# A change to a kernel

A Trainium2 kernel in raw Bass. Each change is traced through the code before it is run; then its result is given, and at the end why.

## The inputs

From the reference program:

~~~python
D_MODEL = 1024
BATCH = 1
SEQ = 512
DEPTH = 1
GRID_W = 64
CTX_LEN = 256
MIX_WIDTH = D_MODEL // 2
HEAD_DIM = 64
GQA_HEADS = MIX_WIDTH // HEAD_DIM
GQA_KV_HEADS = GQA_HEADS // 4
NA_HEADS = MIX_WIDTH // HEAD_DIM
NA_WIN_ROWS = 8
NA_WIN_COLS = 16
FOURIER_WIDTH = MIX_WIDTH
FOURIER_GROUPS = 4
FOURIER_GROUP_DIM = FOURIER_WIDTH // FOURIER_GROUPS
CONV_WIDTH = MIX_WIDTH
CONV_KERNEL = 31
N_BRANCHES = 4
N_EXPERTS = 16
N_EXPERT_GROUPS = 4
EXPERTS_PER_GROUP = N_EXPERTS // N_EXPERT_GROUPS
TOP_K = 2
EXPERT_FF = D_MODEL // 2
Q_BLOCK = 128
ROPE_THETA = 10000.0
EPS = 1e-6
ATTN_SCALE = HEAD_DIM ** -0.5
GQA_Q_WIDTH = GQA_HEADS * HEAD_DIM
GQA_KV_WIDTH = GQA_KV_HEADS * HEAD_DIM
NA_WIDTH = NA_HEADS * HEAD_DIM
PROJ_SIZES = (GQA_Q_WIDTH, GQA_KV_WIDTH, GQA_KV_WIDTH, NA_WIDTH, NA_WIDTH, NA_WIDTH,
              FOURIER_WIDTH, 2 * CONV_WIDTH, N_BRANCHES * D_MODEL)
PROJ_SPLITS = tuple(int(v) for v in np.cumsum(PROJ_SIZES)[:-1])
DEPTH_2 = 2
RET_HEADS = 4
def setup_inputs(seed=0):
    out = dict(first_inputs(seed))
    for name, value in second_inputs(seed + 1).items():
        if name != "x":
            out[name + "_2"] = value
    return out
def setup_inputs(seed=0):
    import zlib
    import numpy as np
    out = dict(_drawn_inputs(seed))
    spreads = {}
    factors = {'norm1_g': 3.274,
     'q_norm_g': 8.0,
     'k_norm_g': 8.0,
     'na_rpb': 8.0,
     'conv_b': 3.572,
     'conv_norm_g': 5.69,
     'attn_norm_w_2': 2.677,
     'ret_norm_w_2': 6.888,
     'dsa_kv_norm_w_2': 8.0,
     'final_norm_w_2': 2.669}
    for name, (base, spread) in spreads.items():
        noise = np.random.default_rng([zlib.crc32(name.encode()), seed]).standard_normal(out[name].shape)
        drawn = base * np.exp(spread * noise) if base else spread * noise
        out[name] = jnp.asarray(drawn.astype(out[name].dtype))
    for name, factor in factors.items():
        out[name] = (out[name] * factor).astype(out[name].dtype)
    return out
~~~

## The kernel

This version passes the check below. Parts that the changes do not touch are left out, as marked.

~~~python
from contextlib import ExitStack
import concourse.bass as bass
from concourse import mybir
import numpy as np
F32 = mybir.dt.float32
F32R = mybir.dt.float32r
I32 = mybir.dt.int32
ALU = mybir.AluOpType
ACT = mybir.ActivationFunctionType
AX = mybir.AxisListType
P = 128
D = 1024
S = 512
C = 256
HD = 64
NK = D // P
NT = S // P
NC = C // P
UN = 512
UK = UN // P
SCALE = HD ** -0.5
EPS = 1e-6
# ... lines 23 to 28 left out
NHEADS = 16
KEYS = S + C
NSEL = 128
TAKEN = -3.0e38
BIG_E = 1.0e30
WIN = 127
# ... lines 35 to 42 left out
class Tally:
# ... lines 44 to 46 left out
    def at(self, name, k=1):
        v = self.n.get(name, 0) + k
        for i, adds in self.frames:
            if adds.get(name, 0):
                v = i * adds[name] + v
        return v
    def next(self, name, k=1):
        v = self.at(name, k)
        self.skip(name, k)
        return v
    def skip(self, name, k=1):
        self.n[name] = self.n.get(name, 0) + k
    def loop(self, count, body):
        key = (self.key, self.loops)
        self.loops += 1
        before = dict(self.n)
# ... lines 63 to 70 left out
class Sems(dict):
    def __init__(self, nc, ctx):
        super().__init__()
        self.nc, self.ctx = nc, ctx
    def __missing__(self, name):
        self[name] = self.ctx.enter_context(self.nc.semaphore(name))
# ... lines 77 to 84 stand in the diff
        n += 16 * k if b == s else 0
        if name == upto:
            break
    return n
def program(nc, t, out, turns, only_first=False):
    ctx = ExitStack()
    with ctx:
        def sb(name, shape, dt=F32):
            return ctx.enter_context(nc.sbuf_tensor(name, shape, dt))
        def flat(ap):
            return ap.rearrange("p a b -> p (a b)")
        sems = Sems(nc, ctx)
        X = sb("X", [P, NT, D])
        BIG = sb("BIG", [P, NT * D])
# ... lines 99 to 101 left out
        WH = [sb(f"WH{i}", [P, UK, UN], F32R) for i in range(2)]
        WL = [sb(f"WL{i}", [P, UK, UN], F32R) for i in range(2)]
        ST = [sb(f"ST{i}", [P, UK, S]) for i in range(2)]
        G = sb("G", [P, NK, S])
        Z = sb("Z", [P, 4, S + 2 * PADT])
        F = sb("F", [P, 2, 512])
        AT = sb("AT", [P, 3 * KEYS])
        QS = [sb(f"QS{i}", [P, S]) for i in range(2)]
        KS = [sb(f"KS{i}", [P, KEYS]) for i in range(2)]
        VS = [sb(f"VS{i}", [P, KEYS // P, HD]) for i in range(2)]
        ES = [sb(f"ES{i}", [P, 14, 64]) for i in range(2)]
# ... lines 113 to 121 left out
        RNW = sb("RNW", [P, 256])
# ... lines 123 to 125 left out
        SM = sb("SM", [P, 4, 32])
# ... lines 127 to 132 left out
        BK = [BKP[:, i * 512:(i + 1) * 512] for i in range(4)]
        SC = ctx.enter_context(nc.psum_tensor("SCP", [P, 1024], F32))
        TP = ctx.enter_context(nc.psum_tensor("TPP", [P, 1024], F32))
        OB = [BK[0][:, 0:HD], BK[1][:, 0:HD]]
        OT = [BK[0][s * HD:(s + 1) * HD, :] for s in range(2)]
        SCS = [SC[:, :], BKP[:, 1024:2048]]
        qT_d = nc.dram_tensor("qT_scratch", (NHEADS, HD, S), F32).ap()
        kT_d = nc.dram_tensor("kT_scratch", (NHEADS, HD, KEYS), F32).ap()
        v_d = nc.dram_tensor("v_scratch", (NHEADS, KEYS, HD), F32).ap()
        yT_d = nc.dram_tensor("yT_scratch", (512, S), F32).ap()
        gate_d = nc.dram_tensor("gate_scratch", (4 * NK, P, S), F32).ap()
        rpb_d = nc.dram_tensor("rpb_scratch", (8 * 15, 64, WIN), F32).ap()
        xg_d = nc.dram_tensor("xg_scratch", (NTILE * SLOTS, D), F32).ap()
        y_d = nc.dram_tensor("y_scratch", (NTILE * SLOTS, D), F32).ap()
        XN = BIG[:].rearrange("p (t d) -> p t d", t=NT)
        BV = BIG[:].rearrange("p (k s) -> p k s", k=NK)
        cH = flat(aH[:]).rearrange("p (k s) -> p k s", k=NK)
        cL = flat(aL[:]).rearrange("p (k s) -> p k s", k=NK)
        CTX = [flat(ST[i][:])[:, 0:D] for i in range(2)]
        CTN = flat(G[:])[:, 0:2 * D].rearrange("p (t d) -> p t d", t=2)
# ... lines 153 to 166 stand in the diff
        VR = F[0:V_ALL, 0, 0:P]
        CWR = F[0:NTAP, 1, :]
        WR = Z[:, 0, 0:NK * NEXP].rearrange("p (k e) -> p k e", k=NK)
        RPB = Z[0:120, 1, 0:WIN]
        RC = flat(ES[1][:])[:, 0:256].rearrange("p (t d) -> p t d", t=NT)
        RS = flat(ES[1][:])[:, 256:512].rearrange("p (t d) -> p t d", t=NT)
        GQ, GK = flat(ES[1][:])[:, 512:576], flat(ES[1][:])[:, 576:640]
        KNW = flat(ES[1][:])[:, 512:640]
# ... lines 175 to 183 left out
        XB = flat(ES[0][:])[:, 0:S]
        UKW, UVW = flat(ES[0][:])[:, 0:256], flat(ES[0][:])[:, 256:512]
        CU, CT = G[:, 0:4, :], G[:, 4:8, :]
        ZF = flat(Z[:])
# ... lines 188 to 191 left out
        CKT, KIT = ZF[:, 0:512], ZF[:, 512:1024]
        SG = ZF[:, 1024:2048].rearrange("p (t c) -> p t c", t=NT)
        SEL, QI = G[:, 0:4, :], G[:, 4:8, :]
        IX = [SEL[:, tt, 0:(tt + 1) * P] for tt in range(NT)]
        RP = TM
# ... lines 197 to 224 left out
        BANKS = [f"bank_free{j}" for j in range(4)]
        @block.sync
        def _(sp):
            T = Tally(sp, turns, "sp", {})
            slot = [0]
            def unit(src, n=UN, paused=False):
                s = slot[0]
                slot[0] ^= 1
                sp.wait_ge(sems["w_lo"], T.next("w_lo"))
                if paused:
                    sp.sem_inc(sems["paused"], 1)
                sp.dma_start(W[s][:, :, 0:n], src.rearrange("(k p) n -> p k n", p=P)).then_inc(sems[f"w_landed{s}"], 16)
            def blk(w, col, n=UN, paused=False):
                for r in range(2):
                    unit(w[r * UN:(r + 1) * UN, bass.ds(col, n)], n, paused)
            def load(dst, src, name):
                sp.dma_start(dst, src).then_inc(sems[name], 16)
            def row(ap, n):
                return ap.rearrange("(o n) -> o n", o=1).to_broadcast([P, n])
            def pick(ap, l):
                return ap[bass.ds(l, 1)].rearrange("a k n -> (a k) n")
# ... lines 246 to 288 left out
            sp.wait_ge(sems["st_filled1"], 4)
# ... lines 290 to 296 left out
                sp.sem_inc(sems["paused"], 1)
                gate_unit(u, col)
            def heads(count, base, nk, bias=None, before=None, gates=None):
                def qk(h, s):
                    for r in range(2):
                        load(QS[s][r * HD:(r + 1) * HD, :], pick(qT_d, h), f"qk_landed{s}")
                        load(KS[s][r * HD:(r + 1) * HD, 0:nk], pick(kT_d, h)[:, 0:nk], f"qk_landed{s}")
# ... lines 304 to 314 left out
                def later(i):
# ... lines 316 to 319 left out
                        sp.sem_inc(sems["paused"], 1)
# ... lines 321 to 323 left out
                    for s in range(2):
                        if bias is None:
                            T.skip("head_nm", NT)
                        else:
                            sp.wait_ge(sems["head_nm"], T.next("head_nm", NT))
                            sp.sem_inc(sems["paused"], 1)
                            bias(i * 2 + (2 + s), s)
                        sp.wait_ge(sems["head_oe"], T.next("head_oe"))
                        sp.sem_inc(sems["paused"], 1)
                        values(i * 2 + (base + 2 + s), s)
                T.loop(count // 2 - 1, later)
                if gates is not None and base == 0:
                    for u in range(2):
                        next_gates(u, gates + 2048 + 256 * u)
                T.skip("head_lo", 2)
# ... lines 339 to 359 stand in the diff
                        sp.wait_ge(sems[f"st_written{b}"], T.next(f"st_written{b}", stored(STORES_2, b)))
                        sp.sem_inc(sems["paused"], 1)
                sp.wait_ge(sems["ret_oe"], T.next("ret_oe", NT))
                sp.sem_inc(sems["paused"], 1)
                if s == 0:
                    load(XB, t["k_dilbias"], "xb_landed")
            for s in range(2):
                sp.wait_ge(sems[f"st_written{s}"], T.at(f"st_written{s}", stored(STORES_1, s, "nv" if s else "kv")))
# ... lines 368 to 370 left out
            sp.wait_ge(sems["rpb_stored"], T.at("rpb_stored", 16 * 8))
            def na_bias(h, s):
                if isinstance(h, int) and h == 0:
                    sp.wait_ge(sems["xg_zeroed"], T.next("xg_zeroed", 16 * NTILE))
                for rr in range(2):
                    src = bass.AP(rpb_d.tensor, h * (15 * 64 * WIN) + ((1 - rr) * 64 * WIN + 63),
# ... lines 377 to 391 left out
            sp.wait_ge(sems["st_written0"], T.next("st_written0", stored(STORES_1, 0)))
# ... lines 393 to 406 left out
            def experts_weights():
# ... lines 408 to 417 left out
                for m, (n, p) in enumerate(UNITS):
# ... lines 419 to 425 left out
                    if p < 4:
                        src = pick(t["w_expert_gu"][0], e)[p * 256:(p + 1) * 256, :]
                    else:
                        src = pick(t["w_expert_down"][0], e)[(p - 4) * 256:(p - 3) * 256, :]
# ... lines 430 to 443 left out
            def layer(l):
                w2 = pick(t["w_in_2"], l)
                blk(w2, 1408)
                sp.wait_ge(sems["es_free"], T.next("es_free"))
                sp.sem_inc(sems["paused"], 1)
                load(TC, t["k_retc"], "lay_landed")
                load(TS, t["k_rets"], "lay_landed")
                load(UKW, pick(t["dsa_w_uk_2"], l), "lay_landed")
                load(UVW, pick(t["dsa_w_uv_2"], l), "lay_landed")
# ... lines 453 to 464 stand in the diff
                blk(wo, UN)
                def chunk(c):
                    blk(pick(t["w_up_2"], l), c * UN)
                    for hf in range(2):
                        unit(t["w_down_2"][bass.ds(l, 1), bass.ds(c * UN, UN), hf * UN:(hf + 1) * UN]
                             .rearrange("a k n -> (a k) n"))
                sp.sem_inc(sems["paused"], 1)
# ... lines 472 to 475 left out
            for i in range(NT):
                sp.wait_ge(sems["out_ready"], T.next("out_ready"))
                sp.dma_start(out[0, i * P:(i + 1) * P, :], XN[:, i, :]).then_inc(sems["out_written"], 16)
            sp.wait_ge(sems["out_written"], T.next("out_written", 16 * NT))
        @block.gpsimd
        def _(pool):
# ... lines 482 to 488 left out
            def store(seq, name, dmas):
                s = [b for n, b, _ in seq if n == name][0]
                assert len(dmas) == [k for n, _, k in seq if n == name][0], name
                pool.wait_ge(sems[f"st_filled{s}"], T.next(f"st_filled{s}"))
                pool.sem_inc(sems["paused"], 1)
                for dst, src in dmas:
                    pool.dma_start(dst, src).then_inc(sems[f"st_written{s}"], 16)
            def qk(dst, s, b0=0, nb=4):
                return [(dst[2 * b:2 * b + 2].rearrange("h d s -> (h d) s"), STB[s][:, b0 + b, 0:dst.shape[2]])
                        for b in range(nb)]
            def vv(dst, s, nt):
                nh = dst.shape[0]
                return [(dst[:, i * P:(i + 1) * P, :].rearrange("h p d -> p h d"),
                         ST[s][:, i, 0:nh * HD].rearrange("p (h d) -> p h d", h=nh)) for i in range(nt)]
# ... lines 503 to 526 left out
            for i in range(NT):
                pool.wait_ge(sems["h2_ready"], i + 1)
                for k in range(2):
                    pool.indirect_dma_start(xg_d, bass.IndirectOffsetOnAxis(ap=SLOT[:, 2 * i + k:2 * i + k + 1], axis=0),
                                            XN[:, i, :], None).then_inc(sems["xg_written"], 16)
            pool.wait_ge(sems["y_stored0"], 16 * ((NTILE + 1) // 2))
            pool.wait_ge(sems["y_stored1"], 16 * (NTILE // 2))
            for i in range(NT):
                for k, dst in enumerate((XN, Y2)):
                    pool.indirect_dma_start(dst[:, i, :], None, y_d,
# ... lines 537 to 547 stand in the diff
                T.loop(2, layer)
            for s in range(2 if only_first else 3):
                pool.wait_ge(sems[f"st_written{s}"],
                             stored(STORES_1, s) + (0 if only_first else 2 * stored(STORES_2, s)))
# ... lines 552 to 554 left out
        def _(pe):
# ... lines 556 to 585 left out
            def blk(act, form, n=UN, nj=4, ready=None):
                unit(act, 0, form, n, True, False, nj, ready)
                unit(act, 4, form, n, False, True, nj, ready)
            def turn(name, src, nt, nk):
                for k in range(nk):
                    if k >= 2:
                        pe.wait_ge(sems[name + "_free"], T.next(name + "_free"))
                    for i in range(nt):
                        c0 = (k % 2) * 512 + i * P
                        mm = pe.transpose(TP[:, c0:c0 + P], src(i, k), IDN[:])
                    mm.then_inc(sems[name + "_tr"], 1)
                pe.wait_ge(sems[name + "_free"], T.next(name + "_free", min(2, nk)))
# ... lines 598 to 631 left out
            pe.wait_ge(sems["tm_ready"], T.next("tm_ready"))
# ... lines 633 to 636 left out
            pe.wait_ge(sems["tm_ready"], T.next("tm_ready"))
# ... lines 638 to 640 left out
            pe.wait_ge(sems["tm_ready"], T.next("tm_ready"))
# ... lines 642 to 662 left out
            def gates(n):
                u, j, half = n // 4, n % 4 // 2, n % 2
# ... lines 665 to 675 left out
            def attend(count, loads, keys, PTB, read, beside=None):
                chunks = lambda n: range(0, keys(n % NT), 512)
                def scores(n):
# ... lines 679 to 681 left out
                    nk = keys(tt)
                    for c0 in range(0, nk, 512):
                        c1 = min(nk, c0 + 512)
# ... lines 685 to 691 stand in the diff
                    pe.wait_ge(sems["head_pn"], T.next("head_pn"))
                    for c, c0 in enumerate(chunks(n)):
                        pe.wait_ge(sems["head_ptc"], T.next("head_ptc:free"))
                        bank = (n if len(chunks(n)) == 1 else c) % 2 * 512
                        for k0 in range(c0, min(c0 + 512, keys(n % NT)), P):
                            mm = pe.transpose(TP[:, bank + k0 - c0:bank + k0 - c0 + P], PR[n % 2][:, k0:k0 + P], IDN[:])
                        mm.then_inc(sems["head_pt"], 1)
                def values(s):
# ... lines 700 to 702 left out
                    pe.wait_ge(sems[f"head_landed{s}"], T.next(f"head_landed{s}", 16 * loads))
# ... lines 704 to 728 left out
                pe.sem_inc(sems["paused"], 1)
# ... lines 730 to 844 left out
            def layer(l):
                pe.wait_ge(sems["norm_xn"], T.next("norm_xn", NT))
                turn("norm", cols_of(XN), NT, NK)
                at = iter([(n, 1 + n // 8, n % 8) for n in range(24)])
                def index():
                    n, tt, ih = next(at)
                    nk = (tt + 1) * P
                    if n >= 2:
                        pe.wait_ge(sems["ix_act"], T.next("ix_act"))
                    p0 = (ih % 2) * HD
                    pe.matmul(SC[:, (n % 2) * 512:(n % 2) * 512 + nk],
                              QI[p0:p0 + HD, ih // 2, tt * P:(tt + 1) * P], KIT[p0:p0 + HD, 0:nk],
                              start=True, stop=True).then_inc(sems["ix_pe"], 1)
                def indexed(u):
                    def go(j):
                        index()
# ... lines 861 to 915 stand in the diff
                turn("norm", cols_of(XN), NT, 2)
                pe.wait_ge(sems["norm_lo"], T.next("norm_lo", 2))
# ... lines 918 to 926 left out
                pe.sem_inc(sems["paused"], 1)
# ... lines 928 to 931 left out
        def _(act):
# ... lines 933 to 941 left out
            def unit(evac=None, more=True):
                if more:
                    hi()
                T.skip("gemm_done:out", 4)
                if evac is not None:
                    T.skip("gemm_done:out", -4)
                    evac()
                    T.skip("gemm_done:out", 4)
            def blk(evac=None, more=True):
                unit()
                unit(evac, more)
                for b in BANKS:
                    T.skip(b)
# ... lines 955 to 976 left out
            def sink(name, nk, dst, w=S):
                for k in range(nk):
                    act.wait_ge(sems[name + "_tr"], T.next(name + "_tr"))
                    act.activation(dst(k), TP[:, (k % 2) * 512:(k % 2) * 512 + w], ACT.Copy).then_inc(
                        sems[name + "_free"], 1)
                act.wait_ge(sems[name + "_free"], T.next(name + "_free", nk))
# ... lines 983 to 1030 left out
            act.sem_inc(sems["st_filled1"], 1)
# ... lines 1032 to 1046 left out
            act.sem_inc(sems["st_filled0"], 1)
# ... lines 1048 to 1101 left out
                act.sem_inc(sems["paused"], 1)
# ... lines 1103 to 1113 left out
            def skip_banks():
                for b in BANKS:
                    T.skip(b)
# ... lines 1117 to 1208 left out
            def layer(l):
# ... lines 1210 to 1213 left out
                at = iter([(n, 1 + n // 8) for n in range(24)])
                def relu():
# ... lines 1216 to 1220 left out
                    act.activation(F[:, n % 2, 0:nk], SC[:, (n % 2) * 512:(n % 2) * 512 + nk], ACT.Relu).then_inc(
                        sems["ix_act"], 1)
                def indexed(u):
                    def go(j):
                        relu()
                        if j == 3 and IXTURNS[u] == 5:
                            relu()
                    return go
                def index_kw():
                    for j in range(4):
                        out(j)
                        act.activation(TM[:, j, 0:64], BK[j][:, 0:64], ACT.Copy)
                        act.activation(TM[:, j, 64:128], BK[j][:, 0:64], ACT.Copy)
                        act.activation(WIX[:, j, :], BK[j][:, 64:72], ACT.Copy,
                                       scale=8 ** -0.5 * 64 ** -0.5).then_inc(sems[BANKS[j]], 1)
                    act.wait_ge(sems[BANKS[3]], T.at(BANKS[3]))
                    act.sem_inc(sems["ki_out"], 1)
# ... lines 1238 to 1244 stand in the diff
                    act.sem_inc(sems["st_filled1"], 1)
                def gemm(evac, mid=None, more=True):
                    unit()
                    if mid:
                        mid()
                    unit(evac, more)
                    for b in BANKS:
                        T.skip(b)
                def relus(u):
                    def go():
# ... lines 1255 to 1282 stand in the diff
                gemm(copies(lambda j: ST[1][:, j, :], UN, 4, "st_filled1"), None, False)
                act.wait_ge(sems["sel_done"], T.next("sel_done"))
# ... lines 1285 to 1293 left out
                def chunk(c, more=True):
                    def relu():
                        for j in range(5):
                            if j < 4:
                                out(j)
                                act.activation(G[:, j, :], BK[j], ACT.Relu).then_inc(sems["e_sig"], 1)
# ... lines 1300 to 1307 left out
                act.sem_inc(sems["paused"], 1)
                T.loop(FF // UN - 1, chunk)
                chunk(FF // UN - 1, False)
            def begin2(name):
                s = [b for n, b, _ in STORES_2 if n == name][0]
                act.wait_ge(sems[f"st_written{s}"], T.next(f"st_written{s}", held[s]))
                held[s] = 16 * [k for n, _, k in STORES_2 if n == name][0]
# ... lines 1315 to 1322 left out
        def _(v):
# ... lines 1324 to 1328 left out
            def link(ins):
                ins.then_inc(sems[link_sem], 1)
                v.wait_ge(sems[link_sem], T.next(link_sem))
# ... lines 1332 to 1337 left out
            def unit(evac=None, more=True):
                if more:
                    lo()
                if evac is not None:
                    evac()
                T.skip("gemm_done:out", 4)
            def blk(evac=None, more=True):
                unit()
                unit(evac, more)
                skip_banks()
            def skip_banks():
                for b in BANKS:
                    T.skip(b)
            def out(j):
                v.wait_ge(sems["gemm_done"], T.at("gemm_done:out", j + 1))
            def rsqrt(y, m, work):
                link(v.tensor_scalar(y.bitcast(I32), m.bitcast(I32), -0.5, float(0x5F3759DF), ALU.mult, ALU.add))
                for _ in range(3):
                    link(v.scalar_tensor_tensor(work, m, -0.5, y, ALU.mult, ALU.mult))
                    link(v.tensor_tensor(work, work, y, ALU.mult))
                    link(v.scalar_tensor_tensor(y, work, 1.5, y, ALU.add, ALU.mult))
# ... lines 1359 to 1440 left out
            v.wait_ge(sems["tm_in"], T.next("tm_in"))
            rms(heads4(TM[:, 0:NC, 0:P]), NC, 2, GK)
            v.sem_inc(sems["tm_ready"], 1)
# ... lines 1444 to 1446 left out
            v.wait_ge(sems["tm_in"], T.next("tm_in"))
# ... lines 1448 to 1452 left out
            v.sem_inc(sems["tm_ready"], 1)
            blk()
            v.wait_ge(sems["tm_in"], T.next("tm_in"))
            rms(heads4(TM[:, :, 0:P]), NT, 2, GK)
            rope(heads4(TM[:, :, 0:P]), NT, 2)
            v.sem_inc(sems["tm_ready"], 1)
            for _ in range(4):
                blk()
            def conv_in():
                for j in range(4):
                    out(j)
                    v.tensor_tensor(Z[:, j, PADT:PADT + S], BK[j], CT[:, j, :], ALU.mult).then_inc(sems[BANKS[j]], 1)
                v.wait_ge(sems[BANKS[3]], T.at(BANKS[3]))
            v.wait_ge(sems["rpb_stored"], T.at("rpb_stored", 16 * 8))
            link(v.memset(Z[:], 0.0))
            blk(conv_in, False)
            def attend(count, keys, bias, put_out, load_incs, other=None, beside=None):
                def remainders(s):
# ... lines 1471 to 1477 stand in the diff
                    if n % NT == 0 and load_incs:
                        v.wait_ge(sems[f"bias_landed{n // NT}"], T.next(f"bias_landed{n // NT}", load_incs))
# ... lines 1480 to 1483 left out
                    else:
                        v.sem_inc(sems["paused"], 1)
# ... lines 1486 to 1525 left out
                v.sem_inc(sems["paused"], 1)
# ... lines 1527 to 1532 left out
                def go(i, s):
                    v.tensor_copy(ST[b][s * HD:(s + 1) * HD, bass.ds(i, 1), :].rearrange("p a q -> p (a q)"),
                                  OT[s]).then_inc(sems["head_oe"], 1)
# ... lines 1536 to 1567 left out
                    v.sem_inc(sems["paused"], 1)
# ... lines 1569 to 1572 left out
            v.wait_ge(sems["st_written0"], T.at("st_written0", stored(STORES_1, 0, "fourier")))
# ... lines 1574 to 1822 left out
            def layer(l):
# ... lines 1824 to 1827 left out
                v.wait_ge(sems["lay_landed"], T.next("lay_landed", 16 * 6))
                at = iter([(n, 1 + n // 8, n % 8) for n in range(24)])
                def index(count):
                    for _ in range(count):
                        n, tt, ih = next(at)
                        nk = (tt + 1) * P
                        v.wait_ge(sems["ix_act"], T.next("ix_act"))
                        w = WIX[:, tt, ih:ih + 1]
                        if ih == 0:
                            ins = v.tensor_scalar(IX[tt], F[:, n % 2, 0:nk], w, None, ALU.mult)
                        else:
# ... lines 1839 to 1844 stand in the diff
                    for r in range(n):
                        v.sem_inc(sems["paused"], 1)
                        link(v.max(TOP[:], IX[tt]))
                        v.sem_inc(sems["paused"], 1)
                        link(v.match_replace(IX[tt], TOP[:], IX[tt], TAKEN))
                def selected(tt):
                    link(v.tensor_scalar(IX[tt], IX[tt], 0.5 * TAKEN, NEG, ALU.is_gt, ALU.mult))
                def rotated():
# ... lines 1853 to 1864 left out
                    v.sem_inc(sems["tm_ready"], 1)
                    index(2)
                def ret_gate():
                    for j in range(4):
                        index(1)
# ... lines 1870 to 1875 stand in the diff
                blk()
# ... lines 1877 to 1931 stand in the diff
                        link(add_max(sb[:, 0:nk], sc[:, 0:nk], src(tt, nk), most))
                    return go
                def to_split(k0):
                    def go(i, s):
                        part = lambda ap: ap[s * HD:(s + 1) * HD, bass.ds(i + k0, 1), :].rearrange("p a q -> p (a q)")
                        link(v.tensor_copy(part(hH), OT[s]))
                        v.tensor_tensor(part(hL), OT[s], part(hH).bitcast(F32), ALU.subtract).then_inc(sems["head_oe"], 1)
# ... lines 1939 to 1945 stand in the diff
                split("norm", 2, hH[:], hL[:], None)
                blk(add_x(0, False))
                blk(add_x(1, False, "x5"))
                link(v.tensor_copy(AF[:, 3, :], VT[:, bass.ds(l * 8 + V_MLP, 8)]))
                normed("norm", lambda i: X[:, i, :], XN, NT)
# ... lines 1951 to 1959 left out
                v.sem_inc(sems["paused"], 1)
# ... lines 1961 to 2025 left out
~~~

## The check

Each version is built for the chip and then run in the instruction-level simulator with its race detector on. The run must end, and the outputs must be finite and agree with the reference within bounds. A version can fail by a data race, a semaphore race, a deadlock, NaN or inf, wrong values, a read of memory that it has not written, or a refusal by the build. The simulator fills memory that was never written with NaN and refuses most reads of bytes that still belong to an earlier tile. The race detector takes semaphore waits and drains, with what follows from them, as order. Queue order serves between TensorE's matmuls and transposes, except in the row-tile case below; on another engine it does not order a compute instruction's write after an earlier compute instruction's read, whatever the distance. It also counts as data races, when nothing orders them, two engines on one PSUM bank and 32-partition quadrant, reads included; two matmuls from different row tiles of one tiling mode into one bank and quadrant; and two Pool instructions in which different Q7 cores both read or both write the same 16 partitions, the cores being counted from each operand's start partition. A wait on an engine's compute instruction covers its earlier compute instructions. Most reads of SBUF or PSUM bytes last written under another tensor's name are refused, padding included.

## Change 1, to the kernel above

~~~diff
--- before.py
+++ after.py
@@ -77,8 +77,10 @@
         return self[name]
 STORES_1 = [("ctx_kv", 0, 2 + 2 * NC), ("ctx_nk", 1, 4), ("ctx_nv", 0, NC), ("nk", 0, 4), ("q", 1, 4),
             ("nq", 1, 4), ("kv", 0, 2 + 2 * NT), ("nv", 1, NT), ("fourier", 0, 1)]
-STORES_2 = [("rv", 1, NT), ("rqk", 0, 4), ("dk", 2, 4), ("sqk", 0, 4), ("sv", 1, NT), ("dq", 0, 4), ("dv", 1, NT)]
+STORES_2 = [("sqk", 0, 4), ("sv", 1, NT), ("rv", 1, NT), ("rqk", 0, 4), ("dk", 2, 4), ("dq", 0, 4), ("dv", 1, NT)]
 IXTURNS = [4, 5, 5, 5, 5]
+TOP_2 = [2, 2, 1, 2, 1, 2, 2, 1, 2, 1]
+TOP_3 = [1] * 12 + [2] * 2
 def stored(seq, s, upto=None):
     n = 0
     for name, b, k in seq:
@@ -153,14 +155,16 @@
         TM = AT[:, 0:NT * 512].rearrange("p (t c) -> p t c", t=NT)
         T1, T2 = G[:, 0:4, :], G[:, 4:8, :]
         U1, U2 = BV[:, 0:4, :], BV[:, 4:8, :]
-        STB = [ST[0][:], ST[1][:], BV[:, 0:4, :]]
+        STB = [ST[0][:], ST[1][:], XN[:, :, 256:768]]
+        RPR = G[:, 4:8, :]
+        OBR = [TP[:, 0:HD], TP[:, 512:512 + HD]]
         PR = [AT[:, b * KEYS:(b + 1) * KEYS] for b in range(2)]
         SB = [AT[:, 2 * KEYS:3 * KEYS], flat(W[1][:, 2:4, :])[:, 0:KEYS]]
         PTB_1 = [(W[0][:], W[1][:, 0:2, :]), (BV[:, 0:4, :], BV[:, 4:6, :])]
         PTB_2 = [(W[0][:],), (XN[:, :, 256:768],)]
         QX = [flat(WH[s][:])[:, 0:S] for s in range(2)]
         KX = [flat(WH[s][:])[:, S:S + KEYS] for s in range(2)]
-        KL = [flat(WH[s][:])[0:HD, S + KEYS:S + 2 * KEYS] for s in range(2)]
+        KL = [flat(WH[s][:])[:, S + KEYS:S + 2 * KEYS] for s in range(2)]
         MW = [W[0][:], W[1][:], G[:, 4:8, :], AT[:, 0:UK * UN].rearrange("p (k n) -> p k n", k=UK)]
         GB, GF = AT[:, 0:D], AT[:, D:2 * D]
         DG = AT[:, 2048:2304]
@@ -339,21 +343,18 @@
                 T.skip("head_nm", 2 * NT)
                 sp.wait_ge(sems["head_oe"], T.next("head_oe", 2))
                 sp.sem_inc(sems["paused"], 1)
-            def retention_heads():
-                def head(h, s):
-                    load(QS[s][0:HD, :], pick(qT_d, h), f"head_landed{s}")
-                    load(KS[s][0:HD, 0:S], pick(kT_d, h)[:, 0:S], f"head_landed{s}")
-                    load(VS[s][:, 0:NT, :], pick(v_d, h)[0:S, :].rearrange("(t p) d -> p t d", p=P), f"head_landed{s}")
-                    load(flat(ES[s][:])[:, 0:S], pick(t["k_decay"], h), f"head_landed{s}")
-                for s in range(2):
-                    sp.wait_ge(sems[f"st_written{s}"], T.at(f"st_written{s}", stored(STORES_2, s, "sv" if s else "sqk")))
-                    sp.sem_inc(sems["paused"], 1)
-                for s in range(2):
-                    head(s, s)
-                for s in range(2):
+            def retention_head(h, s):
+                if h < 2:
+                    for b in range(2):
+                        sp.wait_ge(sems[f"st_written{b}"], T.at(f"st_written{b}", stored(STORES_2, b, "rv" if b else "rqk")))
+                        sp.sem_inc(sems["paused"], 1)
+                else:
                     sp.wait_ge(sems["ret_oe"], T.next("ret_oe", NT))
-                    sp.sem_inc(sems["paused"], 1)
-                    head(2 + s, s)
+                sp.sem_inc(sems["paused"], 1)
+                load(QS[s][0:HD, :], pick(qT_d, h), f"head_landed{s}")
+                load(KS[s][0:HD, 0:S], pick(kT_d, h)[:, 0:S], f"head_landed{s}")
+                load(VS[s][:, 0:NT, :], pick(v_d, h)[0:S, :].rearrange("(t p) d -> p t d", p=P), f"head_landed{s}")
+                load(flat(ES[s][:])[:, 0:S], pick(t["k_decay"], h), f"head_landed{s}")
             def after_retention(s):
                 if s == 0:
                     for b in range(3):
@@ -453,12 +454,16 @@
                 load(KNW, t["dsa_kv_norm_w_2"][bass.ds(l, 1), :].to_broadcast([P, P]), "lay_landed")
                 load(RNW[:], t["ret_norm_w_2"].rearrange("l h d -> l (h d)")[bass.ds(l, 1), :].to_broadcast([P, 256]), "lay_landed")
                 blk(w2, 1920, 72)
+                blk(w2, 1024, 384)
                 blk(w2, 0, paused=True)
                 blk(w2, UN)
-                blk(w2, 1024, 384)
-                for b in (1, 0, 2):
-                    blk(w2, 1992 + b * UN)
-                retention_heads()
+                blk(w2, 1992 + UN)
+                blk(w2, 1992)
+                retention_head(1, 1)
+                retention_head(0, 0)
+                blk(w2, 1992 + 2 * UN)
+                retention_head(2, 0)
+                retention_head(3, 1)
                 heads(12, 4, S, before=after_retention)
                 wo = pick(t["w_out_2"], l)
                 blk(wo, 0)
@@ -537,11 +542,11 @@
                                             bass.IndirectOffsetOnAxis(ap=SLOT[:, 2 * i + k:2 * i + k + 1], axis=0),
                                             ).then_inc(sems[f"yc_landed{i}"], 16)
             def layer(l):
+                store(STORES_2, "sqk", qk(qT_d[4:8], 0, 0, 2) + qk(kT_d[4:8, :, 0:S], 0, 2, 2))
+                store(STORES_2, "sv", vv(v_d[4:8, 0:S, :], 1, NT))
                 store(STORES_2, "rv", vv(v_d[0:4, 0:S, :], 1, NT))
                 store(STORES_2, "rqk", qk(qT_d[0:4], 0, 0, 2) + qk(kT_d[0:4, :, 0:S], 0, 2, 2))
                 store(STORES_2, "dk", qk(kT_d[8:16, :, 0:S], 2))
-                store(STORES_2, "sqk", qk(qT_d[4:8], 0, 0, 2) + qk(kT_d[4:8, :, 0:S], 0, 2, 2))
-                store(STORES_2, "sv", vv(v_d[4:8, 0:S, :], 1, NT))
                 store(STORES_2, "dq", qk(qT_d[8:16], 0))
                 store(STORES_2, "dv", vv(v_d[8:16, 0:S, :], 1, NT))
             if not only_first:
@@ -685,7 +690,7 @@
                         dst = SCS[n % 2][:, c0:c1]
                         pe.matmul(dst, QX[s][:, tt * P:(tt + 1) * P], KX[s][:, c0:c1], start=True, stop=False,
                                   skip_group_check=True)
-                        mm = pe.matmul(dst, QX[s][0:HD, tt * P:(tt + 1) * P], KL[s][:, c0:c1], start=False, stop=True,
+                        mm = pe.matmul(dst, QX[s][:, tt * P:(tt + 1) * P], KL[s][:, c0:c1], start=False, stop=True,
                                        skip_group_check=True)
                     mm.then_inc(sems["head_s"], 1)
                 def turned(n):
@@ -861,55 +866,70 @@
                         if j == 3 and IXTURNS[u] == 5:
                             index()
                     return go
+                def latent_k():
+                    pe.wait_ge(sems["lay_landed"], T.next("lay_landed", 16 * 6))
+                    for b in range(2):
+                        mm = pe.matmul(TP[:, b * 512:(b + 1) * 512], UKW[:, b * P:(b + 1) * P], CKT, start=True, stop=True)
+                    mm.then_inc(sems["uk_pe"], 1)
+                def latent_v():
+                    pe.wait_ge(sems["uk_cp"], T.next("uk_cp"))
+                    for i in range(NT):
+                        mm = pe.matmul(TP[:, i * 256:(i + 1) * 256], CKT[:, i * P:(i + 1) * P], UVW,
+                                       start=True, stop=True, skip_group_check=True)
+                    mm.then_inc(sems["uk_pe"], 1)
+                def latent(j):
+                    indexed(2)(j)
+                    if j == 1:
+                        latent_k()
+                    if j == 3:
+                        latent_v()
+                def retention(u):
+                    def go(j):
+                        hd, part = (u * 4 + j) // 5, (u * 4 + j) % 5
+                        s = hd % 2
+                        if part == 0:
+                            pe.wait_ge(sems[f"head_landed{s}"], T.next(f"head_landed{s}", 64))
+                        if part < 2:
+                            for kt in (2 * part, 2 * part + 1):
+                                if part == 1:
+                                    pe.wait_ge(sems["ret_d"], T.next("ret_d"))
+                                pe.matmul(SC[:, (kt % 2) * 512:(kt % 2) * 512 + S - kt * P], KS[s][0:HD, kt * P:(kt + 1) * P],
+                                          QS[s][0:HD, kt * P:S], start=True, stop=True,
+                                          skip_group_check=True).then_inc(sems["ret_s"], 1)
+                            return
+                        if part == 2:
+                            pe.wait_ge(sems["ret_d"], T.next("ret_d", 2))
+                        for tt in ((0, 1), (2,), (3,))[part - 2]:
+                            if hd or tt >= 2:
+                                pe.wait_ge(sems["ret_oe"], T.next("ret_oe"))
+                            for kt in range(tt + 1):
+                                mm = pe.matmul(OBR[tt % 2], RPR[:, kt, (tt - kt) * P:(tt - kt + 1) * P],
+                                               VS[s][:, kt, :], start=kt == 0, stop=kt == tt, skip_group_check=True)
+                            mm.then_inc(sems["ret_o"], 1)
+                    return go
                 blk(h, "F", ready="norm_lo")
                 blk(h, "T", 72)
-                unit(h, 0, "T", UN, True, False)
+                unit(h, 0, "T", 384, True, False)
                 pe.wait_ge(sems["ki_out"], T.next("ki_out"))
                 turn("sink", cols_of(TM), NT, 1)
-                unit(h, 4, "T", UN, False, True, each=indexed(0))
+                unit(h, 4, "T", 384, False, True, each=indexed(0))
                 unit(h, 0, "T", UN, True, False, each=indexed(1))
-                unit(h, 4, "T", UN, False, True, each=indexed(2))
+                pe.wait_ge(sems["tm_ready"], T.next("tm_ready"))
+                turn("sink", cols_of(TM), NT, 3)
+                unit(h, 4, "T", UN, False, True, each=latent)
+                unit(h, 0, "T", UN, True, False, each=indexed(3))
+                unit(h, 4, "T", UN, False, True, each=indexed(4))
+                pe.wait_ge(sems["uk_cp"], T.next("uk_cp"))
                 pe.wait_ge(sems["tm_ready"], T.next("tm_ready"))
                 turn("sink", cols_of(TM), NT, 4)
-                unit(h, 0, "T", 384, True, False, each=indexed(3))
-                unit(h, 4, "T", 384, False, True, each=indexed(4))
+                pe.wait_ge(sems["ix_act"], T.next("ix_act", 2))
                 unit(h, 0, "F", UN, True, False)
-                pe.wait_ge(sems["tm_ready"], T.next("tm_ready"))
-                turn("sink", cols_of(TM), NT, 3)
-                unit(h, 4, "F", UN, False, True)
-                pe.wait_ge(sems["lay_landed"], T.next("lay_landed", 16 * 6))
-                pe.wait_ge(sems["ix_act"], T.next("ix_act", 2))
-                for b in range(2):
-                    mm = pe.matmul(SC[:, b * 512:(b + 1) * 512], UKW[:, b * P:(b + 1) * P], CKT, start=True, stop=True)
-                for i in range(NT):
-                    mm = pe.matmul(TP[:, i * 256:(i + 1) * 256], CKT[:, i * P:(i + 1) * P], UVW,
-                                   start=True, stop=True, skip_group_check=True)
-                mm.then_inc(sems["uk_pe"], 1)
-                blk(h, "F")
-                blk(h, "T")
-                pe.wait_ge(sems["uk_cp"], T.next("uk_cp"))
-                def ret(i):
-                    for s in range(2):
-                        pe.wait_ge(sems[f"head_landed{s}"], T.next(f"head_landed{s}", 64))
-                        for kt in range(NT):
-                            if kt >= 2:
-                                pe.wait_ge(sems["ret_d"], T.next("ret_d"))
-                            bank = SC if kt % 2 == 0 else TP
-                            pe.matmul(bank[:, 0:S - kt * P], KS[s][0:HD, kt * P:(kt + 1) * P], QS[s][0:HD, kt * P:S],
-                                      start=True, stop=True, skip_group_check=True).then_inc(sems["ret_s"], 1)
-                        pe.wait_ge(sems["ret_d"], T.next("ret_d", 2))
-                        for tt in range(NT):
-                            if tt:
-                                pe.wait_ge(sems["ret_oe"], T.next("ret_oe"))
-                            for kt in range(tt + 1):
-                                mm = pe.matmul(OB[tt % 2], RP[:, kt, (tt - kt) * P:(tt - kt + 1) * P],
-                                               VS[s][:, kt, :], start=kt == 0, stop=kt == tt, skip_group_check=True)
-                            mm.then_inc(sems["ret_o"], 1)
-                        pe.wait_ge(sems["ret_oe"], T.next("ret_oe"))
-                for b in BANKS[:2]:
-                    pe.wait_ge(sems[b], T.at(b))
-                pe.sem_inc(sems["paused"], 1)
-                T.loop(2, ret)
+                unit(h, 4, "F", UN, False, True, each=retention(0))
+                unit(h, 0, "F", UN, True, False, each=retention(1))
+                unit(h, 4, "F", UN, False, True, each=retention(2))
+                unit(h, 0, "T", UN, True, False, each=retention(3))
+                unit(h, 4, "T", UN, False, True, each=retention(4))
+                pe.wait_ge(sems["ret_oe"], T.next("ret_oe", 2))
                 pe.wait_ge(sems["sel_done"], T.next("sel_done"))
                 attend(12, 1, lambda tt: (tt + 1) * P, PTB_2, "head_nm")
                 pe.wait_ge(sems["mix_ready"], T.next("mix_ready"))
@@ -1238,7 +1258,7 @@
                 def ret_vg():
                     for j in range(4):
                         out(j)
-                        indexed(2)(j)
+                        indexed(4)(j)
                         act.activation(ST[1][:, j, 0:256], BK[j][:, 0:256], ACT.Copy)
                         act.activation(SG[:, j, :], BK[j][:, 256:512], ACT.Sigmoid).then_inc(sems["sg_sig"], 1)
                     act.wait_ge(sems["sg_sig"], T.next("sg_sig", 4))
@@ -1255,28 +1275,32 @@
                         for j in range(4):
                             indexed(u)(j)
                     return go
-                def latent():
+                def latent_out(s, dst, src):
+                    act.wait_ge(sems["uk_pe"], T.next("uk_pe"))
+                    act.activation(dst, src, ACT.Copy).then_inc(sems["uk_cp"], 1)
+                    act.wait_ge(sems["uk_cp"], T.next("uk_cp"))
+                    act.sem_inc(sems[f"st_filled{s}"], 1)
+                def latent(j):
+                    if j == 2:
+                        latent_out(0, ST[0][:, 2:4, :], TP[:].rearrange("p (k s) -> p k s", k=2))
+                    indexed(2)(j)
+                def latent_in():
+                    relus(1)()
                     begin2("sqk")
                     sink("sink", 3, lambda k: ST[0][:, k, :] if k < 2 else CKT)
                 gemm(copies(lambda j: QI[:, j, :]))
                 gemm(index_kw)
-                gemm(copies(lambda j: TM[:, j, :], UN, 4, "tm_in", indexed(0)), lambda: sink("sink", 1, lambda k: KIT))
+                gemm(copies(lambda j: TM[:, j, 0:384], 384, 4, "tm_in", indexed(0)), lambda: sink("sink", 1, lambda k: KIT))
+                gemm(copies(lambda j: TM[:, j, :], UN, 4, "tm_in", latent), latent_in)
+                begin2("sv")
+                latent_out(1, ST[1][:, :, 0:256], TP[:].rearrange("p (t c) -> p t c", t=NT))
                 begin2("rv")
-                gemm(ret_vg, relus(1))
+                gemm(ret_vg, relus(3))
                 begin2("rqk")
                 sink("sink", 4, lambda k: ST[0][:, k, :])
                 act.sem_inc(sems["st_filled0"], 1)
-                gemm(copies(lambda j: TM[:, j, 0:384], 384, 4, "tm_in", indexed(4)), relus(3))
-                gemm(copies(lambda j: STB[2][:, j, :], UN, 4, "st_filled2"), latent)
-                begin2("sv")
-                act.wait_ge(sems["uk_pe"], T.next("uk_pe"))
-                act.activation(ST[0][:, 2:4, :], SC[:].rearrange("p (k s) -> p k s", k=2), ACT.Copy)
-                act.activation(ST[1][:, :, 0:256], TP[:].rearrange("p (t c) -> p t c", t=NT), ACT.Copy).then_inc(
-                    sems["uk_cp"], 1)
-                act.wait_ge(sems["uk_cp"], T.next("uk_cp"))
-                act.sem_inc(sems["st_filled0"], 1)
-                act.sem_inc(sems["st_filled1"], 1)
                 act.wait_ge(sems["ix_dve"], T.next("ix_dve", 2))
+                gemm(copies(lambda j: STB[2][:, j, :], UN, 4, "st_filled2"))
                 begin2("dq")
                 gemm(copies(lambda j: ST[0][:, j, :], UN, 4, "st_filled0"))
                 begin2("dv")
@@ -1471,7 +1495,7 @@
                     nk = keys(NT - 1)
                     v.wait_ge(sems["head_hi"], T.next("head_hi"))
                     v.tensor_tensor(QX[s][HD:P, :], QS[s][HD:P, :], QX[s][HD:P, :].bitcast(F32), ALU.subtract)
-                    v.tensor_tensor(KL[s][:, 0:nk], KS[s][0:HD, 0:nk], KX[s][0:HD, 0:nk].bitcast(F32),
+                    v.tensor_tensor(KL[s][:, 0:nk], KS[s][:, 0:nk], KX[s][:, 0:nk].bitcast(F32),
                                     ALU.subtract).then_inc(sems["head_lo"], 1)
                 def top(n, bias):
                     nk = keys(n % NT)
@@ -1839,6 +1863,8 @@
                             ins = v.scalar_tensor_tensor(IX[tt], F[:, n % 2, 0:nk], w, IX[tt], ALU.mult, ALU.add)
                         ins.then_inc(sems["ix_dve"], 1)
                         v.wait_ge(sems["ix_dve"], T.next("ix_dve"))
+                        if n >= 8:
+                            top_rounds(1, 1)
                         if ih == 7:
                             link(v.tensor_tensor(IX[tt][:, nk - P:nk], IX[tt][:, nk - P:nk], CM[:], ALU.add))
                 def top_rounds(tt, n):
@@ -1870,6 +1896,42 @@
                         v.wait_ge(sems["sg_sig"], T.next("sg_sig"))
                         v.tensor_tensor(SG[:, j, :], BK[j][:, 256:512], SG[:, j, :], ALU.mult).then_inc(sems[BANKS[j]], 1)
                     index(1)
+                def retained(q):
+                    hd, part = q // 5, q % 5
+                    s = hd % 2
+                    if part < 2:
+                        for kt in (2 * part, 2 * part + 1):
+                            n = S - kt * P
+                            v.wait_ge(sems["ret_s"], T.next("ret_s"))
+                            v.tensor_tensor(RPR[:, kt, 0:n], SC[:, (kt % 2) * 512:(kt % 2) * 512 + n], flat(ES[s][:])[:, 0:n],
+                                            ALU.mult).then_inc(sems["ret_d"], 1)
+                        return
+                    for tt in ((0, 1), (2,), (3,))[part - 2]:
+                        v.wait_ge(sems["ret_o"], T.next("ret_o"))
+                        v.tensor_copy(XN[:, tt, hd * HD:(hd + 1) * HD], OBR[tt % 2]).then_inc(sems["ret_oe"], 1)
+                def retention_norm(q):
+                    o4 = XN[:, :, 0:256].rearrange("p t (h d) -> p t h d", h=4)
+                    sq = flat(T2)[:, 0:NT * 256].rearrange("p (t h d) -> p t h d", t=NT, h=4)
+                    st = lambda r: SM[:, r, 0:16].rearrange("p (t h) -> p t h", t=NT)
+                    bc = lambda r: st(r).unsqueeze(3).to_broadcast([P, NT, 4, HD])
+                    if q == 0:
+                        link(v.tensor_reduce(st(0), o4, AX.X, ALU.add))
+                    elif q == 1:
+                        link(v.tensor_scalar(SM[:, 1, 0:16], SM[:, 0, 0:16], 1.0 / HD, None, ALU.mult))
+                        link(v.tensor_tensor(o4, o4, bc(1), ALU.subtract))
+                    elif q == 2:
+                        link(v.tensor_tensor(sq, o4, o4, ALU.mult))
+                    elif q == 3:
+                        link(v.tensor_reduce(st(0), sq, AX.X, ALU.add))
+                    elif q == 4:
+                        link(v.tensor_scalar(SM[:, 1, 0:16], SM[:, 0, 0:16], 1.0 / HD, EPS, ALU.mult, ALU.add))
+                        rsqrt(SM[:, 2, 0:16], SM[:, 1, 0:16], SM[:, 3, 0:16])
+                    elif q == 5:
+                        link(v.tensor_tensor(o4, o4, bc(2), ALU.mult))
+                    elif q == 6:
+                        link(v.tensor_tensor(XN[:, :, 0:256], XN[:, :, 0:256], RNW[:].unsqueeze(1).to_broadcast([P, NT, 256]), ALU.mult))
+                    elif q == 7:
+                        link(v.tensor_tensor(XN[:, :, 0:256], XN[:, :, 0:256], SG, ALU.mult))
                 v.tensor_copy(SEL[:, 0, 0:P], CM[:])
                 blk()
                 blk()
@@ -1877,55 +1939,34 @@
                 index(IXTURNS[0])
                 v.wait_ge(sems["tm_in"], T.next("tm_in"))
                 unit()
+                index(1)
+                rms(TM[:, :, 256:384].unsqueeze(2), NT, 1, KNW, P, U2)
+                v.sem_inc(sems["tm_ready"], 1)
+                index(IXTURNS[1] - 1)
+                unit()
+                skip_banks()
+                index(IXTURNS[2])
+                v.wait_ge(sems["tm_in"], T.next("tm_in"))
+                unit()
                 rotated()
                 unit(ret_gate)
                 skip_banks()
-                unit()
-                index(IXTURNS[3])
-                unit()
-                skip_banks()
-                index(IXTURNS[4])
-                v.wait_ge(sems["tm_in"], T.next("tm_in"))
-                rms(TM[:, :, 256:384].unsqueeze(2), NT, 1, KNW, P, U2)
-                v.sem_inc(sems["tm_ready"], 1)
-                for tt in range(1, NT):
-                    for half in range(2):
-                        unit(None, tt < NT - 1 or half == 0)
-                        top_rounds(tt, NSEL // 16)
-                    skip_banks()
-                    selected(tt)
+                selected(1)
+                for u in range(6):
+                    unit(None, u < 5)
+                    for j in range(4):
+                        q = u * 4 + j
+                        if u:
+                            retained(q - 4)
+                        top_rounds(2, TOP_2[q]) if q < 10 else top_rounds(3, TOP_3[q - 10])
+                        if q == 9:
+                            selected(2)
+                    if u % 2:
+                        skip_banks()
+                selected(3)
                 v.sem_inc(sems["sel_done"], 1)
-                v.wait_ge(sems["st_written2"], T.next("st_written2", stored(STORES_2, 2)))
-                def ret(i):
-                    for s in range(2):
-                        for kt in range(NT):
-                            n = S - kt * P
-                            v.wait_ge(sems["ret_s"], T.next("ret_s"))
-                            bank = SC if kt % 2 == 0 else TP
-                            v.tensor_tensor(RP[:, kt, 0:n], bank[:, 0:n], flat(ES[s][:])[:, 0:n], ALU.mult).then_inc(
-                                sems["ret_d"], 1)
-                        for tt in range(NT):
-                            v.wait_ge(sems["ret_o"], T.next("ret_o"))
-                            v.tensor_copy(XN[:, tt, bass.ds(i * (2 * HD) + s * HD, HD)], OB[tt % 2]).then_inc(
-                                sems["ret_oe"], 1)
-                v.sem_inc(sems["paused"], 1)
-                T.loop(2, ret)
                 T.skip("ret_oe", 4 * NT)
                 v.wait_ge(sems["ret_oe"], T.at("ret_oe", 0))
-                o4 = XN[:, :, 0:256].rearrange("p t (h d) -> p t h d", h=4)
-                sq = flat(T2)[:, 0:NT * 256].rearrange("p (t h d) -> p t h d", t=NT, h=4)
-                st = lambda r: SM[:, r, 0:16].rearrange("p (t h) -> p t h", t=NT)
-                bc = lambda r: st(r).unsqueeze(3).to_broadcast([P, NT, 4, HD])
-                link(v.tensor_reduce(st(0), o4, AX.X, ALU.add))
-                link(v.tensor_scalar(SM[:, 1, 0:16], SM[:, 0, 0:16], 1.0 / HD, None, ALU.mult))
-                link(v.tensor_tensor(o4, o4, bc(1), ALU.subtract))
-                link(v.tensor_tensor(sq, o4, o4, ALU.mult))
-                link(v.tensor_reduce(st(0), sq, AX.X, ALU.add))
-                link(v.tensor_scalar(SM[:, 1, 0:16], SM[:, 0, 0:16], 1.0 / HD, EPS, ALU.mult, ALU.add))
-                rsqrt(SM[:, 2, 0:16], SM[:, 1, 0:16], SM[:, 3, 0:16])
-                link(v.tensor_tensor(o4, o4, bc(2), ALU.mult))
-                link(v.tensor_tensor(XN[:, :, 0:256], XN[:, :, 0:256], RNW[:].unsqueeze(1).to_broadcast([P, NT, 256]), ALU.mult))
-                link(v.tensor_tensor(XN[:, :, 0:256], XN[:, :, 0:256], SG, ALU.mult))
                 def biased(src):
                     def go(s, tt, sc, sb, most):
                         nk = (tt + 1) * P
@@ -1939,7 +1980,8 @@
                     return go
                 v.wait_ge(sems["xb_landed"], T.next("xb_landed", 16))
                 attend(12, lambda tt: (tt + 1) * P, biased(lambda tt, nk: SEL[:, tt, 0:nk]), to_split(2), 0,
-                       biased(lambda tt, nk: XB[:, S - nk:S]))
+                       biased(lambda tt, nk: XB[:, S - nk:S]),
+                       lambda i, n: retention_norm(n) if isinstance(i, int) and i == 0 else None)
                 v.sem_inc(sems["mix_ready"], 1)
                 lo()
                 v.sem_inc(sems["es_free"], 1)
~~~

### Trace

1. Hunks in order.
- STORES_2 is reordered; TOP_2 and TOP_3 are new.
- STB[2] moves to XN[:, :, 256:768]. RPR (G 4:8) and OBR (TP) are new. KL grows to 128 partitions.
- sync: retention heads are loaded singly between weight blocks, in column order 1024, 0, 512, dk, dq, dv.
- gpsimd: store order follows STORES_2.
- PE: the second score matmul takes K=128; latent_k, latent_v and retention run inside `each`.
- Scalar: latent_out and latent_in are new, and the gemms are reordered.
- Vector: KL subtraction over 128 partitions, top rounds inside index, retained, and retention_norm beside attend.

2. Do the block orders agree? Sync gives QI, 72, 384, 0, 512, dk, dq, dv. PE runs F, T72, T384, T, T, F, F, T. Scalar runs QI, index_kw, TM 384, TM, ret_vg, dk, dq, dv. Vector has three blk() calls (the third on the unchanged line), then 2+2+6 unit calls, which is sixteen. The last is `unit(None, u < 5)` without lo, matching scalar's `False`. They agree.

3. Do the index and top counts agree? Vector before: 4 + rotated + 5 + 5 + 5 = 24, so rotated holds 5. Now: 4, 1+4, 5, 5, 5 = 24. `if n >= 8: top_rounds(1, 1)` gives 16 rounds on IX[1], complete with its mask at n=7. TOP_2 sums to 16 over q 0..9; TOP_3 gives 12+4 = 16 over q 10..23. The old count was 2 × 128//16 = 16. TOP and IX steps are linked. The counts close.

4. Store slots. Slot 0 is sqk, rqk, dq; slot 1 is sv, rv, dv; each has 4 DMAs, and the last of each slot is unchanged, so `held` sums as before. Scalar fills 0 (sqk), 1 (sv), 1 (rv), 0 (rqk), 2 (dk), 0, 1, which is gpsimd's wait order. begin2("rv") waits for sv, which was already signalled. No cycle.

5. latent on TP. `turn("sink", ..., 3)` waits for one free and then two, so CKT (k=2) is written and TP is drained. PE latent_k at j=1 increments uk_pe to 1. Scalar at j=2 waits for it and copies both banks, making uk_cp 1. PE latent_v at j=3 waits for that. PE index n=13 needs relu(11), which scalar issues after the copy that needs only j=1, so there is no cycle. The second uk_cp is waited before the four-way transpose writes TP.

6. Unit lookahead with sync. Number units from 0; vector's call k makes lo(k+1), and load k needs lo(k-2). Load 13 needs lo(11), made at u=0 before any retained. Heads 1 and 0 then load. PE meets head 0 in unit 11. Load 14 needs lo(12) (u=1); load 15 needs lo(13) (u=2), and hi(13) needs unit 11 done, which needs retained 0 and 1 at u=1. Head 2 needs ret_oe 4, reached at q=4 in unit 12; PE wants head 2 at q=10 in unit 13. Head 3 needs 8, reached at q=9; wanted at q=15. No ring forms.

7. Do the head loads overwrite live data? ES[0] holds UKW and UVW; ES[1] holds TC, TS and KNW. The first two heads wait for st_written through "rqk" and "rv". The rqk store follows rotated and the sink, and PE had passed latent_v before it. All readers are finished.

8. Retention PSUM. SC: PE waits for the last two ix_act, which also separates index's row tile 64 from the new row tile 0. Within a head, kt=2 waits ret_d 1, kt=3 waits 2, and part 2 takes the other two, so both banks are drained before the next head. OBR: head 0 tt=2 waits ret_oe 1, tt=3 waits 2, head 1 tt=0 waits 3, each freeing the same bank. Waits total 2+12+2 = 16, equal to vector's increments. Vector mapping: u=1 gives q 0..3, u=5 gives 16..19, matching retention(0) to retention(4).

9. RPR reuses QI. All index matmuls precede retention on PE, and vector writes after ret_s. For the next head, vector has waited the ret_o of tt=3, so PE's reads are complete. sq in T2 comes after the last ret_o.

10. XN and BIG. U1 and U2 alias all of XN. Vector's scratch use ends before tm_ready, then PE transposes, then scalar writes dk in columns 256:768. Retained writes columns 0:256, disjoint. The removed st_written2 wait on vector: PTB_2[1] is the same region, but sync's after_retention waits `for b in range(3)` at s == 0 before the attend heads, and the copies to PTB descend from those loads. The read of dk is ordered.

11. Removed BANKS wait before attend. SCS[1] and OT use BK. PE's score matmuls need head_lo, from head_hi, from scalar instructions behind the dv copies. A wait on an engine's compute instruction covers its earlier compute instructions. This closes.

12. KL. Extent 512 + 1536 = 2048 fits WH. qk loads both halves of KS, and KX was already read on 128 partitions. The product becomes (qhi+qlo)(khi+klo), only closer to exact. Both PE operands are float32r as before.

13. retention_norm pieces 0..7 fit n over the first pair (2 × NT = 8). It ends before mix_ready, hence before the XN transpose. Whether attend uses SM beside it, and the exact call of beside, stand in left-out lines. SG and RNW are not written by the printed attend. Vector's accumulated reads are preceded by `T.skip("ret_oe", 16)` and a wait for 16.

14. Weighing: no printed line breaks an order or a count. The riskiest new access is scalar's PTB write over the dk staging in XN, closed by sync's `for b in range(3)` wait; next is SM beside attend, unseen. The forecast is a pass, with some doubt from the left-out attend lines.

Verdict before the run: it passes the check (chance of passing: 77 in 100).

### Result

The version passed the check. It also gave the right result on a Trainium2 chip.

## Why change 1 passed

A near version failed with a data race:

~~~text
RaceCondition: Single-core race (core 0)
READ(qT_scratch) without proper synchronization with prior op WRITE(qT_scratch) that updates st_written0 to 448, but this READ only waited on st_written0 >= 432. Both are SDMA packets (numbered per (queue, engine) ring, over the whole run, in the order their producers registered them): prior is packets on SWDGE queue 0 (qPoolDynamic) engines 0,1,2,3,4,5,6,7,8,9,10,11,12,13,14,15 (#122 on engine 0); current is packets on HWDGE queue of SP (qSPDynamicHW) engines 0,1,2,3,4,5,6,7,8,9,10,11,12,13,14,15 (#426 on engine 0): different DMA queues, and nothing but a waited semaphore orders packets acros [cut]
[cut]
~~~

From that version to this one:

~~~diff
--- before.py
+++ after.py
@@ -346,5 +346,7 @@
             def retention_head(h, s):
                 if h < 2:
-                    sp.wait_ge(sems[f"st_written{s}"], T.at(f"st_written{s}", stored(STORES_2, s, "rv" if s else "rqk")))
+                    for b in range(2):
+                        sp.wait_ge(sems[f"st_written{b}"], T.at(f"st_written{b}", stored(STORES_2, b, "rv" if b else "rqk")))
+                        sp.sem_inc(sems["paused"], 1)
                 else:
                     sp.wait_ge(sems["ret_oe"], T.next("ret_oe", NT))
~~~

The easiest place to break is the load of head 1, which now comes first. `retention_head(1, 1)` reads `qT_d` and `kT_d`, written by the "rqk" stores on slot 0, and `v_d`, written by "rv" on slot 1. The stores of both slots must therefore be known complete, whatever `s` is.

The near version waited only on `st_written{s}`, so head 1 waited for slot 1 alone. Its message fits by count. Slot 0 of STORES_1 has 6 + 2 + 4 + 10 + 1 = 23 DMAs, which is 368. "sqk" brings `st_written0` to 432, and the first "rqk" DMA brings it to 448. The read was ordered only up to 432, the end of "sqk". The pair is likely head 1's load of `QS[1]` against the first "rqk" store.

The passing line `for b in range(2):` waits for `st_written0` through "rqk" (496) and for `st_written1` through "rv", before either of the first two heads. `T.at` consumes nothing, so repeating the wait is harmless. Heads 2 and 3 are issued later by the same engine, sync, so its earlier waits cover them too.

The deciding rule is in the message ("different DMA queues, and nothing but a waited semaphore orders packets") and in the Trainium skill's DMA page, which says under "Two DMAs through the same engine are not ordered" that the ordering a kernel author has is the completion semaphore.

The trace in hindsight. The forecast was right, but the trace only touched the deciding place. Step 7 says "The first two heads wait for st_written through "rqk" and "rv"", which is the true protection. It used it to clear the overwriting of `ES`, and never asked who had written `qT_d` when head 1, on slot 1, reads it first. Step 14 ranked another access as riskiest.

Recounted: 24 index turns, 16 rounds in each of tiles 1, 2 and 3, 16 units, and `ret_oe` waits on PE that total 16.

Steps 10, 11 and 13 rested partly on left-out attend lines: who writes PTB, who raises `head_hi`, and whether SM is used beside it. The pass shows that the simulator found no fault there, and the chip gave the right result.

To carry over. When loads are reordered or split per head, list every scratch tensor each load reads and check that a semaphore wait covers each store that wrote it, since a buffer's index need not match the slot its data was stored through.
